# A change to a kernel

A Trainium2 kernel in Tile. Each change is traced through the code before it is run; then its result is given, and at the end why.

## The inputs

From the reference program:

~~~python
D_MODEL = 1024
BATCH = 1
SEQ = 256
DEPTH = 2
MLA_HEADS = 8
MLA_NOPE = 64
MLA_ROPE = 32
MLA_QK = MLA_NOPE + MLA_ROPE
MLA_V = 64
Q_LORA = 384
KV_LORA = 256
ROPE_THETA = 10000.0
Q_BLOCK = 128
MLA_WIDTH = MLA_HEADS * MLA_V
HG_HEADS = 4
HG_DK = 128
HG_DV = 128
HG_CHUNK = 32
HG_KW = HG_HEADS * HG_DK
HG_WIDTH = HG_HEADS * HG_DV
D_FF = -(-8 * D_MODEL // (3 * 256)) * 256
NORM_EPS = 1e-6
IN_SPLITS = (Q_LORA, KV_LORA, MLA_ROPE, HG_KW, HG_KW, HG_WIDTH, HG_WIDTH, D_MODEL, D_MODEL)
D_IN = sum(IN_SPLITS)
kernel_name = "hybrid_mla_hgrn2_gated_merge"
_drawn_inputs = setup_inputs
def setup_inputs(seed: int = 0) -> dict:
    key = jax.random.key(seed)
    ks = jax.random.split(key, 20)
    def w(k, shape, fan_in):
        return jax.random.normal(k, shape, jnp.float32) * fan_in ** -0.5
    def gain(k, shape):
        return 1.0 + 0.02 * jax.random.normal(k, shape, jnp.float32)
    L = DEPTH
    return {
        "x": jax.random.normal(ks[0], (BATCH, SEQ, D_MODEL), jnp.float32),
        "norm_mix": gain(ks[1], (L, D_MODEL)),
        "w_in": w(ks[2], (L, D_MODEL, D_IN), D_MODEL),
        "mla_norm_cq": gain(ks[3], (L, Q_LORA)),
        "mla_w_uq": w(ks[4], (L, Q_LORA, MLA_HEADS * MLA_QK), Q_LORA),
        "mla_norm_ckv": gain(ks[5], (L, KV_LORA)),
        "mla_w_ukv": w(ks[6], (L, KV_LORA, MLA_HEADS * (MLA_NOPE + MLA_V)), KV_LORA),
        "mla_q_norm": gain(ks[7], (L, MLA_QK)),
        "mla_k_norm": gain(ks[8], (L, MLA_QK)),
        "hg_lb_logits": 0.5 * jax.random.normal(ks[9], (L, HG_KW), jnp.float32),
        "hg_out_norm": gain(ks[10], (L, HG_DV)),
        "w_proj_a": w(ks[11], (L, MLA_WIDTH, D_MODEL), MLA_WIDTH),
        "w_proj_b": w(ks[12], (L, HG_WIDTH, D_MODEL), HG_WIDTH),
        "w_out": w(ks[13], (L, D_MODEL, D_MODEL), D_MODEL),
        "norm_ffn": gain(ks[14], (L, D_MODEL)),
        "w_gate": w(ks[15], (L, D_MODEL, D_FF), D_MODEL),
        "w_up": w(ks[16], (L, D_MODEL, D_FF), D_MODEL),
        "w_down": w(ks[17], (L, D_FF, D_MODEL), D_FF),
    }
def setup_inputs(seed=0):
    import zlib
    import numpy as np
    out = dict(_drawn_inputs(seed))
    spreads = {}
    factors = {'mla_norm_cq': 8.0,
     'mla_norm_ckv': 8.0,
     'mla_q_norm': 8.0,
     'mla_k_norm': 8.0,
     'hg_out_norm': 5.457}
    for name, (base, spread) in spreads.items():
        noise = np.random.default_rng([zlib.crc32(name.encode()), seed]).standard_normal(out[name].shape)
        drawn = base * np.exp(spread * noise) if base else spread * noise
        out[name] = __import__('jax').numpy.asarray(drawn.astype(out[name].dtype))
    for name, factor in factors.items():
        out[name] = (out[name] * factor).astype(out[name].dtype)
    return out
~~~

## The kernel

This version passes the check below. Parts that the changes do not touch are left out, as marked.

~~~python
from contextlib import ExitStack
import numpy as np
import concourse.bass as bass
import concourse.tile as tile
from concourse import mybir
# ... lines 6 to 12 stand in the diff
P = 128
T = 256
TT = T // P
D = 1024
KD = D // P
L = 2
NH, NOPE, ROPE, VD = 8, 64, 32, 64
QK = NOPE + ROPE
QL, KVL = 384, 256
HH = 4
DFF = 2816
KF = DFF // P
EPS = 1e-6
SCALE = QK ** -0.5
LEVELS = [1, 2, 4, 8, 16, 32, 64]
# ... lines 28 to 39 stand in the diff
    plan += [(f"gu{i}", 2048) for i in range(KF)]
    plan += [(f"dn{i}", 2048) for i in range(11)]
    return plan
PLAN = chunk_plan()
OFFS = {}
# ... lines 45 to 48 left out
WTOT = _o
# ... lines 50 to 59 left out
def trunk(ctx: ExitStack, tc: tile.TileContext, x_in, w_in, vec_in, gqk_in, cst_in, msk_in, out):
    nc = tc.nc
    V, S, G, PE = nc.vector, nc.scalar, nc.gpsimd, nc.tensor
    cp = ctx.enter_context(tc.tile_pool(name="cp", bufs=1))
    stage = ctx.enter_context(tc.tile_pool(name="stage", bufs=3))
# ... lines 65 to 72 stand in the diff
    nxt = [0]
    def load(upto):
        while nxt[0] < min(upto, len(order)):
            l, n, w = order[nxt[0]]
            st = stage.tile([P, WMAX], F32, name="st")
            o = OFFS[n]
            nc.sync.dma_start(st[:, :w], w_in[l, :, o:o + w])
# ... lines 80 to 89 stand in the diff
    def weights(l, n):
        i = order.index((l, n, dict(PLAN)[n]))
        load(i + 2)
        return ready.pop((l, n))
    xT = cp.tile([P, KD, T], F32, name="xT")
    vec = cp.tile([P, L, NV], F32, name="vec")
    nc.sync.dma_start(vec, vec_in)
# ... lines 97 to 112 stand in the diff
        G.tensor_tensor(out_, in_, nhalf[:, :n], ALU.pow)
    l0 = vec[:, 0, V_LB:V_LB + HH]
    l1 = vec[:, 1, V_LB:V_LB + HH]
    lbt = cp.tile([P, 6, HH], F32, name="lbt")
    V.tensor_tensor(lbt[:, 0], l0, l1, ALU.max)
    V.tensor_tensor(lbt[:, 1], l0, lbt[:, 0], ALU.subtract)
    V.tensor_tensor(lbt[:, 2], l1, lbt[:, 0], ALU.subtract)
    S.activation(lbt[:, 1:3], lbt[:, 1:3], AF.Exp)
    V.tensor_tensor(lbt[:, 3], lbt[:, 1], lbt[:, 2], ALU.add)
    V.reciprocal(lbt[:, 3], lbt[:, 3])
    V.tensor_tensor(lbt[:, 1], lbt[:, 1], lbt[:, 3], ALU.mult)
    V.tensor_tensor(lbt[:, 2], lbt[:, 2], lbt[:, 3], ALU.mult)
    V.tensor_tensor(lbt[:, 5], lbt[:, 1], lbt[:, 2], ALU.add)
    lbm = cp.tile([P, L, HH], F32, name="lbm")
    V.tensor_tensor(lbt[:, 4], lbt[:, 1], lbt[:, 1], ALU.subtract)
    V.tensor_tensor(lbt[:, 5], lbt[:, 5], lbt[:, 1], ALU.subtract)
    V.tensor_scalar(lbt[:, 4:6], lbt[:, 4:6], 0.0, None, ALU.max)
    V.tensor_scalar(lbm, lbt[:, 4:6], -1.0, 1.0, ALU.mult, ALU.add)
    AT = cp.tile([P, HH * TT, P], F32, name="AT")
    G.memset(AT, 0.0)
    def bc(ap, shape):
        return ap.broadcast_to(shape)
    def split(hi, lo, src, scale=None):
        if scale is None:
            S.copy(hi, src)
            V.tensor_tensor(lo, src, hi.bitcast(F32), ALU.subtract)
        else:
            S.activation(hi, src, AF.Copy if isinstance(scale, float) else AF.Identity, scale=scale)
            V.scalar_tensor_tensor(lo, src, scale, hi.bitcast(F32), ALU.mult, ALU.subtract)
    def mm3(ps, pairs):
        n = len(pairs)
        for i, ((ah, al), (bh, bl)) in enumerate(pairs):
            PE.matmul(ps, ah, bh, start=i == 0, stop=False)
# ... lines 146 to 154 stand in the diff
        return [p[:, 0:1] for p in ps]
    def norm_in(l, col):
        xh = lay.tile([P, KD, T], F32R, name="xh")
        xl = lay.tile([P, KD, T], F32R, name="xl")
        for k in range(KD):
            split(xh[:, k], xl[:, k], xT[:, k], vec[:, l, col + k:col + k + 1])
        ss = token_stats(xT, KD, "x")
        ms = wk.tile([P, TT], F32, name="ms")
        for t in range(TT):
# ... lines 164 to 173 stand in the diff
        return xh, xl, r, rb
    for l in range(L):
        xh, xl, r, rb = norm_in(l, V_MIX)
        xs = [(xh[:, k], xl[:, k]) for k in range(KD)]
# ... lines 178 to 184 stand in the diff
            W = weights(l, f"t{ci}")
            tiles = T_CHUNKS[ci]
            ps = acc.tile([P, 2, T], F32, name="acc")
            for j in range(len(tiles)):
                o = j * KD * P
                mm3(ps[:, j], [(W(o + k * P, P), xs[k]) for k in range(KD)])
            n = len(tiles)
            a = tiles[0]
            rbb = bc(rb.unsqueeze(1), [P, n, T])
            for lo, hi, dst in ((0, 5, cq), (5, 9, hf), (9, 13, hq), (13, 17, sg)):
                if lo <= a < hi:
# ... lines 196 to 202 stand in the diff
            tchunk(ci)
        ch = mixp.tile([P, 5, T], F32R, tag="B", name="ch")
        cl = mixp.tile([P, 5, T], F32R, tag="C", name="cl")
        for k in range(5):
            split(ch[:, k], cl[:, k], cq[:, k], vec[:, l, V_CQ + k:V_CQ + k + 1])
        lat = []
        for a, n, d in ((0, 3, QL), (3, 2, KVL)):
            ss = token_stats(cq[:, a:a + n], n, f"c{a}")
            ms = mixp.tile([P, TT], F32, name=f"msc{a}")
            for t in range(TT):
                V.tensor_scalar(ms[:, t:t + 1], ss[t], 1.0 / d, EPS, ALU.mult, ALU.add)
            rc = mixp.tile([P, TT], F32, name=f"rc{a}")
            power(rc, ms)
            rc2 = mixp.tile([P, TT], F32, name=f"rcs{a}")
            V.reciprocal(rc2, ms)
# ... lines 218 to 228 stand in the diff
            V.tensor_scalar(kk[:, h], kk[:, h], lbm[:, l, h:h + 1], None, ALU.mult)
            V.tensor_scalar(ff[:, h], kk[:, h], -1.0, 1.0, ALU.mult, ALU.add)
        def level_scores(h, b):
            ps = hgp.tile([P, 512], F32, name="hgp")
            pv = ps.rearrange("p (i n c) -> p i n c", i=HH * TT, n=64 // h)
            for hd in range(HH):
                for t in range(TT):
                    rhs = hq[:, hd, t * P:(t + 1) * P].rearrange("p (n u c) -> p n u c", u=2, c=h)[:, :, 1]
                    PE.matmul(pv[:, hd * TT + t], kk[:, hd, t * P:(t + 1) * P], rhs, start=True, stop=True)
# ... lines 238 to 414 stand in the diff
                cols = slice(hd * P, (hd + 1) * P)
# ... lines 416 to 437 stand in the diff
            W = weights(l, f"proj{i}")
            for j in range(2):
                m = 2 * i + j
                ps = acc.tile([P, 2, T], F32, name="acc")
# ... lines 442 to 450 stand in the diff
            W = weights(l, f"out{i}")
            ps = acc.tile([P, 2, T], F32, name="acc")
            for j in range(2):
                o = j * KD * P
                mm3(ps[:, j], [(W(o + k * P, P), (yh[:, k], yl[:, k])) for k in range(KD)])
            V.tensor_tensor(xT[:, 2 * i:2 * i + 2], xT[:, 2 * i:2 * i + 2], ps, ALU.add)
        mixp.release()
        xh, xl, r, rb = norm_in(l, V_FFN)
        ffp = tc.alloc_tile_pool(name=f"ffn{l}", bufs=1)
        fh = ffp.tile([P, KF, T], F32R, tag="X", name="fh")
        fl = ffp.tile([P, KF, T], F32R, tag="Y", name="fl")
        for m in range(KF):
            W = weights(l, f"gu{m}")
            ps = acc.tile([P, 2, T], F32, name="acc")
# ... lines 465 to 476 stand in the diff
        for m in range(KD):
            ps = acc.tile([P, 2, T], F32, name="acc")
            pairs = []
            for k in range(KF):
                i = m * KF + k
                if cur is None or cur[0] != i // 16:
                    cur = (i // 16, weights(l, f"dn{i // 16}"))
                pairs.append((cur[1]((i % 16) * P, P), (fh[:, k], fl[:, k])))
            mm3(ps[:, 0], pairs)
            V.tensor_tensor(xT[:, m], xT[:, m], ps[:, 0], ALU.add)
# ... lines 487 to 489 left out
def _tiles(w, ks, ms):
    return w.reshape(ks, P, ms, P).transpose(1, 2, 0, 3)
def _pack(inp):
    f = lambda n: np.asarray(inp[n])
    W = np.empty((L, P, WTOT), np.float32)
# ... lines 495 to 497 left out
    def put(l, n, a):
        a = a.reshape(P, -1)
        W[l, :, OFFS[n]:OFFS[n] + a.shape[1]] = a
    for l in range(L):
        wi = w_in[l].reshape(KD, P, -1).transpose(1, 0, 2)
        for ci, tiles in enumerate(T_CHUNKS):
            put(l, f"t{ci}", np.stack([wi[:, :, T_TILES[i]:T_TILES[i] + P] for i in tiles], 1))
        put(l, "hia", wi[:, :, O_HI:O_HI + 272])
        put(l, "hib", np.concatenate([wi[:, :, O_HI + 272:O_HI + 512], wi[:, :, O_KPE:O_KPE + ROPE]], 2))
        for i in range(2):
            put(l, f"uq{i}", w_uq[l][:, 384 * i:384 * i + 384].reshape(3, P, 384).transpose(1, 0, 2))
        put(l, "ukv", w_ukv[l].reshape(2, P, 1024).transpose(1, 0, 2))
        ab = np.stack([_tiles(pa[l], 4, 8), _tiles(pb[l], 4, 8)], 2)
        o = _tiles(wo[l], KD, 8)
# ... lines 512 to 514 left out
        gu = np.stack([_tiles(wg[l], KD, KF), _tiles(wu[l], KD, KF)], 2)
        for m in range(KF):
            put(l, f"gu{m}", gu[:, m])
        dn = _tiles(wd[l], KF, KD).reshape(P, KD * KF, P)
# ... lines 519 to 521 left out
    vec = np.stack([np.concatenate([cols(f(n)[l]) for n in ("norm_mix", "norm_ffn", "mla_norm_cq", "mla_norm_ckv", "hg_out_norm", "hg_lb_logits")], 1) for l in range(L)], 1)
    gqk = np.stack([f("mla_q_norm"), f("mla_k_norm")], 1)
    gqk = np.broadcast_to(gqk[None], (P, L, 2, QK))
    pos = np.arange(T, dtype=np.float32)
    inv = (np.float32(1.0) / np.power(np.float32(10000.0), np.arange(0, ROPE, 2, dtype=np.float32) / np.float32(ROPE))).astype(np.float32)
    ang = (pos[:, None] * inv[None, :]).astype(np.float64)
    co, si = np.cos(ang).astype(np.float32), np.sin(ang).astype(np.float32)
    cs = np.stack([np.concatenate([co, co], 1), np.concatenate([-si, si], 1)], 1)
# ... lines 530 to 536 stand in the diff
        t = i[(i // h) % 2 == 1]
# ... lines 538 to 544 stand in the diff
    import concourse.bacc as _bacc
    from concourse.bass_utils import run_bass_kernel_spmd as _run
    packed = {n: np.ascontiguousarray(a) for n, a in _pack(inputs).items()}
    nc = _bacc.Bacc("TRN2", target_bir_lowering=False, num_devices=1)
    arrays, args = {}, []
    for n, a in packed.items():
# ... lines 551 to 557 stand in the diff
    return np.ascontiguousarray(o.transpose(1, 0, 2).reshape(D, T).T)[None]
~~~

## The check

Each version is built for the chip and then run in the instruction-level simulator with its race detector on. The run must end, and the outputs must be finite and agree with the reference within bounds. A version can fail by a data race, a semaphore race, a deadlock, NaN or inf, wrong values, a read of memory that it has not written, or a refusal by the build. The simulator fills memory that was never written with NaN and refuses most reads of bytes that still belong to an earlier tile. Tile gives a tile its slot at its first write; tiles of one tag take their slots in the order in which the code first writes them, while other ready work may be reordered; a deadlock over slots is found when the kernel is built.

## Change 1, to the kernel above

~~~diff
--- before.py
+++ after.py
@@ -6,7 +6,7 @@
 from concourse._compat import with_exitstack
 F32 = mybir.dt.float32
 F32R = mybir.dt.float32r
-U32 = mybir.dt.uint32
+U8 = mybir.dt.uint8
 AF = mybir.ActivationFunctionType
 ALU = mybir.AluOpType
 AX = mybir.AxisListType
@@ -28,12 +28,14 @@
 V_MIX, V_FFN, V_CQ, V_CKV, V_OUT, V_LB = 0, 8, 16, 19, 21, 22
 NV = 26
 WMAX = 2176
-SUB = {1024: 1024, 2048: 1024, 2176: 1088, 1152: 1152}
+SUB = {1024: 1024, 2048: 1024, 2176: 1088, 1152: 768}
 O_CQ, O_CKV, O_KPE, O_HQ, O_HF, O_HI, O_HG, O_GA, O_GB = 0, 384, 640, 672, 1184, 1696, 2208, 2720, 3744
 def chunk_plan():
     plan = [("t0", 1024)]
-    plan += [(f"t{i}", 2048) for i in range(1, 7)]
-    plan += [("hia", 2176), ("hib", 2176), ("uq0", 1152), ("uq1", 1152), ("ukv", 2048)]
+    plan += [(f"t{i}", 2048) for i in range(1, 3)]
+    plan += [("hib", 2176), ("ukv", 2048), ("uq0", 1152), ("uq1", 1152)]
+    plan += [(f"t{i}", 2048) for i in range(3, 7)]
+    plan += [("hia", 2176)]
     plan += [(f"t{i}", 2048) for i in range(7, 17)]
     plan += [(f"proj{i}", 2048) for i in range(4)]
     plan += [(f"out{i}", 2048) for i in range(4)]
@@ -65,8 +67,9 @@
     wsp = ctx.enter_context(tc.tile_pool(name="wsp", bufs=5))
     lay = ctx.enter_context(tc.tile_pool(name="lay", bufs=1))
     wk = ctx.enter_context(tc.tile_pool(name="wk", bufs=2))
-    acc = ctx.enter_context(tc.tile_pool(name="acc", bufs=3, space=bass.MemoryType.PSUM))
-    mis = ctx.enter_context(tc.tile_pool(name="mis", bufs=3, space=bass.MemoryType.PSUM))
+    acc = ctx.enter_context(tc.tile_pool(name="acc", bufs=2, space=bass.MemoryType.PSUM))
+    prj = ctx.enter_context(tc.tile_pool(name="prj", bufs=2, space=bass.MemoryType.PSUM))
+    trp = ctx.enter_context(tc.tile_pool(name="trp", bufs=2, space=bass.MemoryType.PSUM))
     hgp = ctx.enter_context(tc.tile_pool(name="hgp", bufs=2, space=bass.MemoryType.PSUM))
     order = [(l, n, w) for l in range(L) for n, w in PLAN]
     ready = {}
@@ -80,10 +83,11 @@
             sub = SUB[w]
             parts = []
             for c in range(0, w, sub):
-                wh = wsp.tile([P, 1152], F32R, name="wh")
-                wl = wsp.tile([P, 1152], F32R, name="wl")
-                S.copy(wh[:, :sub], st[:, c:c + sub])
-                V.tensor_tensor(wl[:, :sub], st[:, c:c + sub], wh[:, :sub].bitcast(F32), ALU.subtract)
+                wh = wsp.tile([P, 1088], F32R, name="wh")
+                wl = wsp.tile([P, 1088], F32R, name="wl")
+                n_ = min(sub, w - c)
+                S.copy(wh[:, :n_], st[:, c:c + n_])
+                V.tensor_tensor(wl[:, :n_], st[:, c:c + n_], wh[:, :n_].bitcast(F32), ALU.subtract)
                 parts.append((wh, wl))
             ready[(l, n)] = lambda o, m, parts=parts, sub=sub: tuple(t[:, o % sub:o % sub + m] for t in parts[o // sub])
             nxt[0] += 1
@@ -97,16 +101,16 @@
     for q in range(4):
         nc.sync.dma_start(xT[:, 2 * q:2 * q + 2], x_in[:, 2 * q:2 * q + 2])
     load(1)
-    cst = cp.tile([P, 4 * P + TT * 2 * ROPE], F32, name="cst")
+    cst = cp.tile([P, 3 * P + 8 + TT * 2 * ROPE], F32, name="cst")
     nc.sync.dma_start(cst, cst_in)
     ident = cst[:, 0:P]
     ones = cst[:, P:2 * P]
     cmask = cst[:, 2 * P:3 * P]
-    nhalf = cst[:, 3 * P:4 * P]
-    cs = cst[:, 4 * P:].rearrange("p (t c r) -> p t c r", t=TT, c=2)
+    nhalf = cst[:, 3 * P:3 * P + 8]
+    cs = cst[:, 3 * P + 8:].rearrange("p (t c r) -> p t c r", t=TT, c=2)
     gqk = cp.tile([P, L, 2, QK], F32, name="gqk")
     nc.sync.dma_start(gqk, gqk_in)
-    msk = cp.tile([P, 8 * 64 + P], U32, name="msk")
+    msk = cp.tile([P, 8 * 64 + P], U8, name="msk")
     nc.sync.dma_start(msk, msk_in)
     def power(out_, in_):
         n = in_.shape[-1]
@@ -146,9 +150,9 @@
             PE.matmul(ps, ah, bl, start=False, stop=False)
             PE.matmul(ps, al, bh, start=False, stop=i == n - 1)
     def token_stats(src, kt, name):
-        ps = [mis.tile([P, 512], F32, name="mis") for _ in range(TT)]
+        ps = [prj.tile([P, 512], F32, name="prj") for _ in range(TT)]
         for k in range(kt):
-            sq = wk.tile([P, T], F32, tag="w1", bufs=4, name="sq")
+            sq = wk.tile([P, T], F32, tag="w1", bufs=3, name="sq")
             S.activation(sq, src[:, k], AF.Square)
             for t in range(TT):
                 PE.matmul(ps[t][:, 0:1], sq[:, t * P:(t + 1) * P], ones[:, 0:1], start=k == 0, stop=k == kt - 1)
@@ -164,10 +168,10 @@
             V.tensor_scalar(ms[:, t:t + 1], ss[t], 1.0 / D, EPS, ALU.mult, ALU.add)
         r = lay.tile([P, TT], F32, name="r")
         power(r, ms)
-        dg = wk.tile([P, TT, P], F32, name="dg", bufs=1)
+        dg = wk.tile([P, TT, P], F32, tag="gs", name="dg")
         for t in range(TT):
             V.tensor_scalar(dg[:, t], ident, r[:, t:t + 1], None, ALU.mult)
-        ps = mis.tile([P, 512], F32, name="mis")
+        ps = prj.tile([P, 512], F32, name="prj")
         PE.matmul(ps[:, :T], ones, dg.rearrange("p t c -> p (t c)"), start=True, stop=True)
         rb = lay.tile([P, T], F32, name="rb")
         S.copy(rb, ps[:, :T])
@@ -178,7 +182,7 @@
         mixp = tc.alloc_tile_pool(name=f"mix{l}", bufs=1)
         cq = mixp.tile([P, 5, T], F32, tag="A", name="cq")
         hf = mixp.tile([P, HH, T], F32, tag="H", name="hf")
-        hq = mixp.tile([P, HH, T], F32, name="hq")
+        hq = mixp.tile([P, HH, T], F32, tag="Q", name="hq")
         sg = mixp.tile([P, HH, T], F32, name="sg")
         gab = mixp.tile([P, KD, 2, T], F32, name="gab")
         def tchunk(ci):
@@ -196,7 +200,7 @@
                     V.tensor_tensor(dst[:, a - lo:a - lo + n], ps[:, :n], rbb, ALU.mult)
             if a >= 17:
                 m = (a - 17) // 2
-                g = wk.tile([P, 2, T], F32, tag="w2", bufs=4, name="gs")
+                g = wk.tile([P, 2, T], F32, name="gs", bufs=2)
                 V.tensor_tensor(g, ps, rbb, ALU.mult)
                 S.activation(gab[:, m], g, AF.Tanh, scale=0.5)
         for ci in range(3):
@@ -218,11 +222,171 @@
             V.tensor_scalar(rc2, rc2, 1.0 / QK, None, ALU.mult)
             lat.append((rc, rc2))
         (rcq, rcq2), (rckv, rckv2) = lat
-        for ci in range(3, 7):
-            tchunk(ci)
+        hv = mixp.tile([P, TT, HH * P], F32, name="hv")
+        kpe = mixp.tile([P, TT, ROPE], F32, name="kpe")
+        def hchunk(ci):
+            n = 272
+            W = weights(l, "hia" if ci == 0 else "hib")
+            for t in range(TT):
+                ps = acc.tile([P, 512], F32, name="acc")
+                tok = slice(t * P, (t + 1) * P)
+                mm3(ps[:, :n], [((xh[:, k, tok], xl[:, k, tok]), W(k * n, n)) for k in range(KD)])
+                nv = n if ci == 0 else 512 - n
+                if ci == 1:
+                    S.activation(kpe[:, t], ps[:, nv:n], AF.Identity, scale=r[:, t:t + 1])
+                S.activation(hv[:, t, ci * n:ci * n + nv], ps[:, :nv], AF.Identity, scale=r[:, t:t + 1])
+        gq = gqk[:, l, 0]
+        gk = gqk[:, l, 1]
+        gn = mixp.tile([P, NOPE], F32, name="gn")
+        G.tensor_tensor(gn, gq[:, :NOPE], gk[:, :NOPE], ALU.mult)
+        rope = mixp.tile([P, 2, TT, 2, ROPE], F32, name="rope")
+        HR = ROPE // 2
+        for s, g in ((0, gq), (1, gk)):
+            for t in range(TT):
+                G.tensor_tensor(rope[:, s, t, 0], cs[:, t, 0], g[:, NOPE:], ALU.mult)
+                G.tensor_tensor(rope[:, s, t, 1, :HR], cs[:, t, 1, :HR], g[:, NOPE + HR:], ALU.mult)
+                G.tensor_tensor(rope[:, s, t, 1, HR:], cs[:, t, 1, HR:], g[:, NOPE:NOPE + HR], ALU.mult)
+        hchunk(1)
+        qT = mixp.tile([QK, NH, T], F32, tag="F", name="qT")
+        kT = mixp.tile([QK, NH, T], F32, tag="G", name="kT")
+        av = mixp.tile([P, TT, NH, VD], F32, name="av")
+        kro = []
+        for t in range(TT):
+            kr = mixp.tile([P, ROPE], F32, name=f"kr{t}")
+            krs = wk.tile([P, ROPE], F32, name="krs")
+            sspe = wk.tile([P, 1], F32, name="sspe")
+            S.activation(krs, kpe[:, t], AF.Square, accum_out=sspe)
+            mpe = mixp.tile([P, 1], F32, name=f"mpe{t}")
+            V.tensor_scalar(mpe, sspe, 1.0 / QK, EPS, ALU.mult, ALU.add)
+            G.tensor_tensor(kr, kpe[:, t], rope[:, 1, t, 0], ALU.mult)
+            krt = wk.tile([P, ROPE], F32, name="krt")
+            G.tensor_tensor(krt[:, :HR], kpe[:, t, HR:], rope[:, 1, t, 1, :HR], ALU.mult)
+            G.tensor_tensor(krt[:, HR:], kpe[:, t, :HR], rope[:, 1, t, 1, HR:], ALU.mult)
+            G.tensor_tensor(kr, kr, krt, ALU.add)
+            kro.append((kr, mpe))
+        def heads_T(dst, src, t, i):
+            ps = trp.tile([P, 512], F32, name="trp")
+            for h in range(4):
+                PE.transpose(ps[:QK, h * P:(h + 1) * P], src[:, h], ident)
+            S.copy(dst[:, 4 * i:4 * i + 4, t * P:(t + 1) * P], ps[:QK].rearrange("p (h c) -> p h c", h=4))
+        def keys(W, t, i):
+            kr, mpe = kro[t]
+            tok = slice(t * P, (t + 1) * P)
+            ps = prj.tile([P, 512], F32, name="prj")
+            mm3(ps, [((ch[:, 3 + k, tok], cl[:, 3 + k, tok]), W(k * 1024 + i * 512, 512)) for k in range(2)])
+            pv = ps.rearrange("p (h d) -> p h d", d=NOPE + VD)
+            hs = slice(4 * i, 4 * i + 4)
+            s2 = wk.tile([P, 4, QK], F32, name="s2")
+            kh = wk.tile([P, 4, QK], F32, tag="qk", bufs=4, name="kh")
+            S.copy(kh[:, :, :NOPE], pv[:, :, :NOPE])
+            S.activation(av[:, t, hs], pv[:, :, NOPE:], AF.Identity, scale=rckv[:, t:t + 1])
+            G.tensor_tensor(s2[:, :, :NOPE], kh[:, :, :NOPE], kh[:, :, :NOPE], ALU.mult)
+            mk = wk.tile([P, 4], F32, name="mk")
+            V.tensor_reduce(mk, s2[:, :, :NOPE], AX.X, ALU.add)
+            V.tensor_scalar(mk, mk, rckv2[:, t:t + 1], mpe, ALU.mult, ALU.add)
+            rk = wk.tile([P, 4], F32, name="rk")
+            power(rk, mk)
+            rkc = wk.tile([P, 4], F32, name="rkc")
+            V.tensor_scalar(rkc, rk, rckv[:, t:t + 1], None, ALU.mult)
+            V.tensor_tensor(kh[:, :, :NOPE], kh[:, :, :NOPE], bc(rkc.unsqueeze(2), [P, 4, NOPE]), ALU.mult)
+            G.tensor_tensor(kh[:, :, NOPE:], bc(kr.unsqueeze(1), [P, 4, ROPE]), bc(rk.unsqueeze(2), [P, 4, ROPE]), ALU.mult)
+            return lambda: heads_T(kT, kh, t, i)
+        ssq = mixp.tile([P, TT, NH], F32, name="ssq")
+        def queries(W, t, i):
+            tok = slice(t * P, (t + 1) * P)
+            ps = prj.tile([P, 512], F32, name="prj")
+            mm3(ps[:, :384], [((ch[:, k, tok], cl[:, k, tok]), W(k * 384, 384)) for k in range(3)])
+            pv = ps[:, :384].rearrange("p (h d) -> p h d", d=QK)
+            hs = slice(4 * i, 4 * i + 4)
+            s2 = wk.tile([P, 4, QK], F32, name="s2")
+            qh = wk.tile([P, 4, QK], F32, tag="qk", bufs=4, name="qh")
+            S.activation(s2, pv, AF.Square)
+            V.tensor_tensor(qh[:, :, :NOPE], pv[:, :, :NOPE], bc(gn.unsqueeze(1), [P, 4, NOPE]), ALU.mult)
+            V.tensor_tensor(qh[:, :, NOPE:], pv[:, :, NOPE:], bc(rope[:, 0, t, 0].unsqueeze(1), [P, 4, ROPE]), ALU.mult)
+            sw = wk.tile([P, 4, ROPE], F32, name="sw")
+            V.tensor_tensor(sw[:, :, :HR], pv[:, :, NOPE + HR:], bc(rope[:, 0, t, 1, :HR].unsqueeze(1), [P, 4, HR]), ALU.mult)
+            V.tensor_tensor(sw[:, :, HR:], pv[:, :, NOPE:NOPE + HR], bc(rope[:, 0, t, 1, HR:].unsqueeze(1), [P, 4, HR]), ALU.mult)
+            V.tensor_reduce(ssq[:, t, hs], s2, AX.X, ALU.add)
+            G.tensor_tensor(qh[:, :, NOPE:], qh[:, :, NOPE:], sw, ALU.add)
+            return lambda: heads_T(qT, qh, t, i)
+        later = []
+        W = weights(l, "ukv")
+        for t, i in ((0, 0), (0, 1), (1, 0), (1, 1)):
+            later.append(keys(W, t, i))
+            if len(later) > 2:
+                later.pop(0)()
+        for i in range(2):
+            W = weights(l, f"uq{i}")
+            for t in range(TT):
+                later.append(queries(W, t, i))
+                later.pop(0)()
+        while later:
+            later.pop(0)()
+        sc = mixp.tile([P, TT, NH], F32, name="sc")
+        nsc = mixp.tile([P, TT, NH], F32, name="nsc")
+        for t in range(TT):
+            mq = wk.tile([P, NH], F32, name="mq")
+            V.tensor_scalar(mq, ssq[:, t], rcq2[:, t:t + 1], EPS, ALU.mult, ALU.add)
+            power(sc[:, t], mq)
+            V.tensor_scalar(sc[:, t], sc[:, t], rcq[:, t:t + 1], SCALE, ALU.mult, ALU.mult)
+            V.tensor_scalar(nsc[:, t], sc[:, t], -1.0, None, ALU.mult)
+        ah = mixp.tile([P, 4, T], F32R, tag="B", name="ah")
+        al = mixp.tile([P, 4, T], F32R, tag="C", name="al")
+        def scores(t, h0, hb):
+            ns = (t + 1) * P
+            ps = prj.tile([P, 512], F32, name="prj")
+            pv = ps.rearrange("p (h s) -> p h s", s=ns)
+            for h in range(hb):
+                PE.matmul(pv[:, h], qT[:, h0 + h, t * P:(t + 1) * P], kT[:, h0 + h, :ns], start=True, stop=True)
+            V.tensor_tensor(pv[:, :, t * P:], pv[:, :, t * P:], bc(cmask.unsqueeze(1), [P, hb, P]), ALU.add)
+            mx = wk.tile([P, 4], F32, name="mx")
+            V.tensor_reduce(mx[:, :hb], pv, AX.X, ALU.max)
+            nb = wk.tile([P, 4], F32, name="nb")
+            V.tensor_tensor(nb[:, :hb], mx[:, :hb], nsc[:, t, h0:h0 + hb], ALU.mult)
+            pr = wk.tile([P, 512], F32, name="pr")
+            sm = wk.tile([P, 4], F32, name="sm")
+            prv = pr.rearrange("p (h s) -> p h s", s=ns)
+            for h in range(hb):
+                S.activation(prv[:, h], pv[:, h], AF.Exp, bias=nb[:, h:h + 1], scale=sc[:, t, h0 + h:h0 + h + 1], accum_out=sm[:, h:h + 1])
+            return pr, sm
+        def values(t, h0, hb, pr, sm, on):
+            pt = trp.tile([P, 512], F32, name="trp")
+            for c in range(4):
+                PE.transpose(pt[:, c * P:(c + 1) * P], pr[:, c * P:(c + 1) * P], ident)
+            pT = wk.tile([P, 4, P], F32, name="pT")
+            S.copy(pT, pt.rearrange("p (c s) -> p c s", c=4))
+            po = trp.tile([P, 512], F32, name="trp")
+            for h in range(hb):
+                for s in range(t + 1):
+                    PE.matmul(po[:, h * VD:(h + 1) * VD], pT[:, h * (t + 1) + s], av[:, s, h0 + h], start=s == 0, stop=s == t)
+            rs = wk.tile([P, 4], F32, name="rs")
+            V.reciprocal(rs[:, :hb], sm[:, :hb])
+            V.tensor_tensor(on[:, h0:h0 + hb], po[:, :hb * VD].rearrange("p (h d) -> p h d", d=VD), bc(rs[:, :hb].unsqueeze(2), [P, hb, VD]), ALU.mult)
+        def attn_out(t, on):
+            pt = trp.tile([P, 512], F32, name="trp")
+            onf = on.rearrange("p h d -> p (h d)")
+            for c in range(4):
+                PE.transpose(pt[:, c * P:(c + 1) * P], onf[:, c * P:(c + 1) * P], ident)
+            split(ah[:, :, t * P:(t + 1) * P], al[:, :, t * P:(t + 1) * P], pt.rearrange("p (c s) -> p c s", c=4))
+        def attention():
+            prev = None
+            for t in range(TT):
+                hb = 4 // (t + 1)
+                on = wk.tile([P, NH, VD], F32, name="on", bufs=1)
+                for h0 in range(0, NH, hb):
+                    cur = (t, h0, hb) + scores(t, h0, hb) + (on,)
+                    if prev:
+                        values(*prev)
+                        if prev[0] != t:
+                            attn_out(prev[0], prev[5])
+                    prev = cur
+                    yield
+            values(*prev)
+            attn_out(prev[0], prev[5])
+            yield
         kk = hf
         ff = mixp.tile([P, HH, T], F32, tag="A", name="ff")
-        for h in range(HH):
+        def gates(h):
             S.activation(kk[:, h], kk[:, h], AF.Exp)
             G.tensor_scalar(kk[:, h], kk[:, h], 1.0, None, ALU.add)
             V.reciprocal(kk[:, h], kk[:, h])
@@ -238,177 +402,10 @@
             ov = AT.rearrange("p i (n u c) -> p i n u c", u=2, c=h)[:, :, :, 1]
             mv = msk[:, b * 64:(b + 1) * 64].rearrange("p (n c) -> p n c", c=h)
             V.copy_predicated(ov, bc(mv.unsqueeze(1), [P, HH * TT, 64 // h, h]), pv)
-        for i in range(2):
-            ps = hgp.tile([P, 512], F32, name="hgp")
-            for hd in range(2):
-                for t in range(TT):
-                    c = hd * TT + t
-                    PE.matmul(ps[:, c * P:(c + 1) * P], kk[:, 2 * i + hd, t * P:(t + 1) * P], hq[:, 2 * i + hd, t * P:(t + 1) * P], start=True, stop=True)
-            V.copy_predicated(AT[:, 4 * i:4 * i + 4], bc(msk[:, 512:640].unsqueeze(1), [P, 4, P]), ps.rearrange("p (i c) -> p i c", i=4))
-        hqf = hq.rearrange("p h t -> p (h t)")
-        kkf = kk.rearrange("p h t -> p (h t)")
-        tot = ff.rearrange("p h t -> p (h t)")
-        V.tensor_tensor(hqf, hqf, tot, ALU.mult)
-        for b, h in enumerate(LEVELS):
-            level_scores(h, b)
-            n = HH * T // (2 * h)
-            tv = tot.rearrange("p (n u) -> p n u", u=2)
-            qv = hqf.rearrange("p (n u c) -> p n u c", u=2, c=h)[:, :, 1]
-            kv = kkf.rearrange("p (n u c) -> p n u c", u=2, c=h)[:, :, 0]
-            V.tensor_tensor(qv, qv, bc(tv[:, :, 0:1], [P, n, h]), ALU.mult)
-            G.tensor_tensor(kv, kv, bc(tv[:, :, 1:2], [P, n, h]), ALU.mult)
-            tn = mixp.tile([P, HH * T // 2], F32, tag="tot", name="tot")[:, :n] if b % 2 == 0 else ff.rearrange("p h t -> p (h t)")[:, :n]
-            G.tensor_tensor(tn, tv[:, :, 0], tv[:, :, 1], ALU.mult)
-            tot = tn
-        ps = hgp.tile([P, 512], F32, name="hgp")
-        for hd in range(HH):
-            PE.matmul(ps[:, hd * P:(hd + 1) * P], kk[:, hd, 0:P], hq[:, hd, P:2 * P], start=True, stop=True)
         ATo = mixp.tile([P, HH, P], F32, name="ATo")
-        S.copy(ATo, ps.rearrange("p (h c) -> p h c", h=HH))
-        hv = mixp.tile([P, TT, HH * P], F32, name="hv")
-        kpe = mixp.tile([P, TT, ROPE], F32, name="kpe")
-        n = 272
-        for ci in range(2):
-            W = weights(l, "hia" if ci == 0 else "hib")
-            for t in range(TT):
-                ps = acc.tile([P, 512], F32, name="acc")
-                tok = slice(t * P, (t + 1) * P)
-                mm3(ps[:, :n], [((xh[:, k, tok], xl[:, k, tok]), W(k * n, n)) for k in range(KD)])
-                nv = n if ci == 0 else 512 - n
-                S.activation(hv[:, t, ci * n:ci * n + nv], ps[:, :nv], AF.Identity, scale=r[:, t:t + 1])
-                if ci == 1:
-                    S.activation(kpe[:, t], ps[:, nv:n], AF.Identity, scale=r[:, t:t + 1])
-        gq = gqk[:, l, 0]
-        gk = gqk[:, l, 1]
-        gn = mixp.tile([P, NOPE], F32, name="gn")
-        G.tensor_tensor(gn, gq[:, :NOPE], gk[:, :NOPE], ALU.mult)
-        rope = mixp.tile([P, 2, TT, 2, ROPE], F32, name="rope")
-        HR = ROPE // 2
-        for s, g in ((0, gq), (1, gk)):
-            for t in range(TT):
-                G.tensor_tensor(rope[:, s, t, 0], cs[:, t, 0], g[:, NOPE:], ALU.mult)
-                G.tensor_tensor(rope[:, s, t, 1, :HR], cs[:, t, 1, :HR], g[:, NOPE + HR:], ALU.mult)
-                G.tensor_tensor(rope[:, s, t, 1, HR:], cs[:, t, 1, HR:], g[:, NOPE:NOPE + HR], ALU.mult)
-        qh = mixp.tile([P, TT, NH, QK], F32, tag="D", name="qh")
-        ssq = mixp.tile([P, TT, NH], F32, name="ssq")
-        for i in range(2):
-            W = weights(l, f"uq{i}")
-            for t in range(TT):
-                tok = slice(t * P, (t + 1) * P)
-                ps = mis.tile([P, 512], F32, name="mis")
-                mm3(ps[:, :384], [((ch[:, k, tok], cl[:, k, tok]), W(k * 384, 384)) for k in range(3)])
-                pv = ps[:, :384].rearrange("p (h d) -> p h d", d=QK)
-                hs = slice(4 * i, 4 * i + 4)
-                s2 = wk.tile([P, 4, QK], F32, tag="w2", bufs=4, name="s2")
-                S.activation(s2, pv, AF.Square)
-                V.tensor_reduce(ssq[:, t, hs], s2, AX.X, ALU.add)
-                V.tensor_tensor(qh[:, t, hs, :NOPE], pv[:, :, :NOPE], bc(gn.unsqueeze(1), [P, 4, NOPE]), ALU.mult)
-                V.tensor_tensor(qh[:, t, hs, NOPE:], pv[:, :, NOPE:], bc(rope[:, 0, t, 0].unsqueeze(1), [P, 4, ROPE]), ALU.mult)
-                sw = wk.tile([P, 4, ROPE], F32, name="sw", bufs=2)
-                V.tensor_tensor(sw[:, :, :HR], pv[:, :, NOPE + HR:], bc(rope[:, 0, t, 1, :HR].unsqueeze(1), [P, 4, HR]), ALU.mult)
-                V.tensor_tensor(sw[:, :, HR:], pv[:, :, NOPE:NOPE + HR], bc(rope[:, 0, t, 1, HR:].unsqueeze(1), [P, 4, HR]), ALU.mult)
-                G.tensor_tensor(qh[:, t, hs, NOPE:], qh[:, t, hs, NOPE:], sw, ALU.add)
-        sc = mixp.tile([P, TT, NH], F32, name="sc")
-        nsc = mixp.tile([P, TT, NH], F32, name="nsc")
-        for t in range(TT):
-            mq = wk.tile([P, NH], F32, name="mq")
-            V.tensor_scalar(mq, ssq[:, t], rcq2[:, t:t + 1], EPS, ALU.mult, ALU.add)
-            power(sc[:, t], mq)
-            V.tensor_scalar(sc[:, t], sc[:, t], rcq[:, t:t + 1], SCALE, ALU.mult, ALU.mult)
-            V.tensor_scalar(nsc[:, t], sc[:, t], -1.0, None, ALU.mult)
-        kh = mixp.tile([P, TT, NH, QK], F32, tag="E", name="kh")
-        av = mixp.tile([P, TT, NH, VD], F32, name="av")
-        ssk = mixp.tile([P, TT, NH], F32, name="ssk")
-        W = weights(l, "ukv")
-        for t in range(TT):
-            tok = slice(t * P, (t + 1) * P)
-            kr = wk.tile([P, ROPE], F32, name="kr")
-            krs = wk.tile([P, ROPE], F32, name="krs")
-            sspe = wk.tile([P, 1], F32, name="sspe")
-            S.activation(krs, kpe[:, t], AF.Square, accum_out=sspe)
-            mpe = wk.tile([P, 1], F32, name="mpe")
-            V.tensor_scalar(mpe, sspe, 1.0 / QK, EPS, ALU.mult, ALU.add)
-            G.tensor_tensor(kr, kpe[:, t], rope[:, 1, t, 0], ALU.mult)
-            krt = wk.tile([P, ROPE], F32, name="krt")
-            G.tensor_tensor(krt[:, :HR], kpe[:, t, HR:], rope[:, 1, t, 1, :HR], ALU.mult)
-            G.tensor_tensor(krt[:, HR:], kpe[:, t, :HR], rope[:, 1, t, 1, HR:], ALU.mult)
-            G.tensor_tensor(kr, kr, krt, ALU.add)
-            for i in range(2):
-                ps = mis.tile([P, 512], F32, name="mis")
-                mm3(ps, [((ch[:, 3 + k, tok], cl[:, 3 + k, tok]), W(k * 1024 + i * 512, 512)) for k in range(2)])
-                pv = ps.rearrange("p (h d) -> p h d", d=NOPE + VD)
-                hs = slice(4 * i, 4 * i + 4)
-                s2 = wk.tile([P, 4, QK], F32, tag="w2", bufs=4, name="s2")
-                S.activation(s2[:, :, :NOPE], pv[:, :, :NOPE], AF.Square)
-                V.tensor_reduce(ssk[:, t, hs], s2[:, :, :NOPE], AX.X, ALU.add)
-                S.activation(av[:, t, hs], pv[:, :, NOPE:], AF.Identity, scale=rckv[:, t:t + 1])
-                mk = wk.tile([P, 4], F32, name="mk")
-                V.tensor_scalar(mk, ssk[:, t, hs], rckv2[:, t:t + 1], mpe, ALU.mult, ALU.add)
-                rk = wk.tile([P, 4], F32, name="rk")
-                power(rk, mk)
-                rkc = wk.tile([P, 4], F32, name="rkc")
-                V.tensor_scalar(rkc, rk, rckv[:, t:t + 1], None, ALU.mult)
-                V.tensor_tensor(kh[:, t, hs, :NOPE], pv[:, :, :NOPE], bc(rkc.unsqueeze(2), [P, 4, NOPE]), ALU.mult)
-                G.tensor_tensor(kh[:, t, hs, NOPE:], bc(kr.unsqueeze(1), [P, 4, ROPE]), bc(rk.unsqueeze(2), [P, 4, ROPE]), ALU.mult)
-        qT = mixp.tile([QK, NH, T], F32, tag="F", name="qT")
-        kT = mixp.tile([QK, NH, T], F32, tag="G", name="kT")
-        for t in range(TT):
-            for src, dst in ((qh, qT), (kh, kT)):
-                for i in range(2):
-                    ps = mis.tile([P, 512], F32, name="mis")
-                    for h in range(4):
-                        PE.transpose(ps[:QK, h * P:(h + 1) * P], src[:, t, 4 * i + h], ident)
-                    S.copy(dst[:, 4 * i:4 * i + 4, t * P:(t + 1) * P], ps[:QK].rearrange("p (h c) -> p h c", h=4))
-        ah = mixp.tile([P, 4, T], F32R, tag="B", name="ah")
-        al = mixp.tile([P, 4, T], F32R, tag="C", name="al")
-        for t in range(TT):
-            ns = (t + 1) * P
-            hb = 512 // ns
-            mx = wk.tile([P, NH], F32, name="mx")
-            sm = wk.tile([P, NH], F32, name="sm")
-            nb = wk.tile([P, NH], F32, name="nb")
-            po = mis.tile([P, 512], F32, name="mis")
-            for h0 in range(0, NH, hb):
-                ps = mis.tile([P, 512], F32, name="mis")
-                pv = ps.rearrange("p (h s) -> p h s", s=ns)
-                for h in range(hb):
-                    PE.matmul(pv[:, h], qT[:, h0 + h, t * P:(t + 1) * P], kT[:, h0 + h, :ns], start=True, stop=True)
-                hs = slice(h0, h0 + hb)
-                V.tensor_tensor(pv[:, :, t * P:], pv[:, :, t * P:], bc(cmask.unsqueeze(1), [P, hb, P]), ALU.add)
-                V.tensor_reduce(mx[:, hs], pv, AX.X, ALU.max)
-                V.tensor_tensor(nb[:, hs], mx[:, hs], nsc[:, t, hs], ALU.mult)
-                pr = wk.tile([P, 512], F32, tag="w2", bufs=4, name="pr")
-                prv = pr.rearrange("p (h s) -> p h s", s=ns)
-                for h in range(hb):
-                    S.activation(prv[:, h], pv[:, h], AF.Exp, bias=nb[:, h0 + h:h0 + h + 1], scale=sc[:, t, h0 + h:h0 + h + 1], accum_out=sm[:, h0 + h:h0 + h + 1])
-                pt = mis.tile([P, 512], F32, name="mis")
-                for c in range(4):
-                    PE.transpose(pt[:, c * P:(c + 1) * P], pr[:, c * P:(c + 1) * P], ident)
-                pT = wk.tile([P, 4, P], F32, tag="w2", bufs=4, name="pT")
-                S.copy(pT, pt.rearrange("p (c s) -> p c s", c=4))
-                for h in range(hb):
-                    for s in range(t + 1):
-                        PE.matmul(po[:, (h0 + h) * VD:(h0 + h + 1) * VD], pT[:, h * (t + 1) + s], av[:, s, h0 + h], start=s == 0, stop=s == t)
-            rs = wk.tile([P, NH], F32, name="rs")
-            V.reciprocal(rs, sm)
-            on = wk.tile([P, NH, VD], F32, tag="w2", bufs=4, name="on")
-            V.tensor_tensor(on, po.rearrange("p (h d) -> p h d", h=NH), bc(rs.unsqueeze(2), [P, NH, VD]), ALU.mult)
-            pt = mis.tile([P, 512], F32, name="mis")
-            onf = on.rearrange("p h d -> p (h d)")
-            for c in range(4):
-                PE.transpose(pt[:, c * P:(c + 1) * P], onf[:, c * P:(c + 1) * P], ident)
-            ptv = pt.rearrange("p (c s) -> p c s", c=4)
-            split(ah[:, :, t * P:(t + 1) * P], al[:, :, t * P:(t + 1) * P], ptv)
-        for ci in range(7, 9):
-            tchunk(ci)
-        for h in range(HH):
-            th = wk.tile([P, T], F32, tag="w1", bufs=4, name="thg")
-            S.activation(th, sg[:, h], AF.Tanh, scale=0.5)
-            V.scalar_tensor_tensor(sg[:, h], th, 1.0, sg[:, h], ALU.add, ALU.mult)
-        ob = mixp.tile([P, HH, T], F32, tag="D", name="ob")
-        bh = mixp.tile([P, HH, T], F32R, tag="E", name="bh")
+        bh = mixp.tile([P, HH, T], F32R, tag="H", name="bh")
         bl = mixp.tile([P, HH, T], F32R, tag="A", name="bl")
-        for t in range(TT):
+        def rec_out(t):
             tok = slice(t * P, (t + 1) * P)
             po = hgp.tile([P, 512], F32, name="hgp")
             for hd in range(HH):
@@ -416,22 +413,81 @@
                 if t == 1:
                     PE.matmul(po[:, cols], ATo[:, hd], hv[:, 0, cols], start=True, stop=False)
                 PE.matmul(po[:, cols], AT[:, hd * TT + t], hv[:, t, cols], start=t == 0, stop=True)
-            s3 = wk.tile([P, 512], F32, tag="w2", bufs=4, name="s3")
+            s3 = wk.tile([P, 512], F32, tag="w3", name="s3")
             S.activation(s3, po, AF.Square)
             so = wk.tile([P, HH], F32, name="so")
             V.tensor_reduce(so, s3.rearrange("p (h d) -> p h d", h=HH), AX.X, ALU.add)
             V.tensor_scalar(so, so, 1.0 / P, EPS, ALU.mult, ALU.add)
             ro = wk.tile([P, HH], F32, name="ro")
             power(ro, so)
-            ono = wk.tile([P, HH, P], F32, tag="w2", bufs=4, name="ono")
+            ono = wk.tile([P, HH, P], F32, tag="w3", name="ono")
             V.tensor_tensor(ono, po.rearrange("p (h d) -> p h d", h=HH), bc(ro.unsqueeze(2), [P, HH, P]), ALU.mult)
             pt = hgp.tile([P, 512], F32, name="hgp")
             for hd in range(HH):
                 PE.transpose(pt[:, hd * P:(hd + 1) * P], ono[:, hd], ident)
-            V.scalar_tensor_tensor(ob[:, :, tok], pt.rearrange("p (h c) -> p h c", h=HH), vec[:, l, V_OUT:V_OUT + 1], sg[:, :, tok], ALU.mult, ALU.mult)
-            split(bh[:, :, tok], bl[:, :, tok], ob[:, :, tok], 0.5)
-        for ci in range(9, 17):
+            ob = wk.tile([P, HH, P], F32, tag="w3", name="ob")
+            V.scalar_tensor_tensor(ob, pt.rearrange("p (h c) -> p h c", h=HH), vec[:, l, V_OUT:V_OUT + 1], sg[:, :, tok], ALU.mult, ALU.mult)
+            split(bh[:, :, tok], bl[:, :, tok], ob, 0.5)
+        def recurrence():
+            for i in range(2):
+                ps = hgp.tile([P, 512], F32, name="hgp")
+                for hd in range(2):
+                    for t in range(TT):
+                        c = hd * TT + t
+                        PE.matmul(ps[:, c * P:(c + 1) * P], kk[:, 2 * i + hd, t * P:(t + 1) * P], hq[:, 2 * i + hd, t * P:(t + 1) * P], start=True, stop=True)
+                V.copy_predicated(AT[:, 4 * i:4 * i + 4], bc(msk[:, 512:640].unsqueeze(1), [P, 4, P]), ps.rearrange("p (i c) -> p i c", i=4))
+            hqf = hq.rearrange("p h t -> p (h t)")
+            kkf = kk.rearrange("p h t -> p (h t)")
+            fff = ff.rearrange("p h t -> p (h t)")
+            tot = fff
+            V.tensor_tensor(hqf, hqf, tot, ALU.mult)
+            yield
+            for b, h in enumerate(LEVELS):
+                level_scores(h, b)
+                n = HH * T // (2 * h)
+                tv = tot.rearrange("p (n u) -> p n u", u=2)
+                qv = hqf.rearrange("p (n u c) -> p n u c", u=2, c=h)[:, :, 1]
+                kv = kkf.rearrange("p (n u c) -> p n u c", u=2, c=h)[:, :, 0]
+                V.tensor_tensor(qv, qv, bc(tv[:, :, 0:1], [P, n, h]), ALU.mult)
+                G.tensor_tensor(kv, kv, bc(tv[:, :, 1:2], [P, n, h]), ALU.mult)
+                tn = mixp.tile([P, HH * T // 2], F32, tag="tot", name="tot")[:, :n] if b % 2 == 0 else fff[:, :n]
+                G.tensor_tensor(tn, tv[:, :, 0], tv[:, :, 1], ALU.mult)
+                tot = tn
+                yield
+            ps = hgp.tile([P, 512], F32, name="hgp")
+            for hd in range(HH):
+                PE.matmul(ps[:, hd * P:(hd + 1) * P], kk[:, hd, 0:P], hq[:, hd, P:2 * P], start=True, stop=True)
+            S.copy(ATo, ps.rearrange("p (h c) -> p h c", h=HH))
+            yield
+            for t in range(TT):
+                rec_out(t)
+                yield
+        at = attention()
+        rec = recurrence()
+        next(at)
+        for ci in (3, 4):
             tchunk(ci)
+            for h in (2 * ci - 6, 2 * ci - 5):
+                gates(h)
+            next(at)
+        for ci in (5, 6):
+            tchunk(ci)
+            next(at)
+        for ci in [0] + list(range(7, 17)):
+            next(at, None)
+            next(rec, None)
+            if ci == 0:
+                hchunk(0)
+            else:
+                tchunk(ci)
+            if ci == 8:
+                for h in range(HH):
+                    th = wk.tile([P, T], F32, tag="w1", bufs=3, name="thg")
+                    S.activation(th, sg[:, h], AF.Tanh, scale=0.5)
+                    V.scalar_tensor_tensor(sg[:, h], th, 1.0, sg[:, h], ALU.add, ALU.mult)
+        for g in (at, rec):
+            for _ in g:
+                pass
         yh = mixp.tile([P, KD, T], F32R, tag="F", name="yh")
         yl = mixp.tile([P, KD, T], F32R, tag="G", name="yl")
         for i in range(4):
@@ -442,9 +498,9 @@
                 for s, (sh, sl) in enumerate(((ah, al), (bh, bl))):
                     o = (j * 2 + s) * 4 * P
                     mm3(ps[:, s], [(W(o + k * P, P), (sh[:, k], sl[:, k])) for k in range(4)])
-                g = wk.tile([P, 2, T], F32, tag="w2", bufs=4, name="gs")
+                g = wk.tile([P, 2, T], F32, name="gs", bufs=2)
                 V.scalar_tensor_tensor(g, gab[:, m], 1.0, ps, ALU.add, ALU.mult)
-                y = wk.tile([P, T], F32, tag="w1", bufs=4, name="y")
+                y = wk.tile([P, T], F32, tag="w1", bufs=3, name="y")
                 G.tensor_tensor(y, g[:, 0], g[:, 1], ALU.add)
                 split(yh[:, m], yl[:, m], y, 0.5)
         for i in range(4):
@@ -465,12 +521,12 @@
             for j in range(2):
                 o = j * KD * P
                 mm3(ps[:, j], [(W(o + k * P, P), (xh[:, k], xl[:, k])) for k in range(KD)])
-            g = wk.tile([P, 2, T], F32, tag="w2", bufs=4, name="gs")
+            g = wk.tile([P, 2, T], F32, name="gs", bufs=2)
             V.tensor_tensor(g, ps, bc(rb.unsqueeze(1), [P, 2, T]), ALU.mult)
-            th = wk.tile([P, T], F32, tag="w1", bufs=4, name="th")
+            th = wk.tile([P, T], F32, tag="w1", bufs=3, name="th")
             S.activation(th, g[:, 0], AF.Tanh, scale=0.5)
             V.scalar_tensor_tensor(th, th, 1.0, g[:, 0], ALU.add, ALU.mult)
-            hd = wk.tile([P, T], F32, tag="w1", bufs=4, name="hd")
+            hd = wk.tile([P, T], F32, tag="w1", bufs=3, name="hd")
             G.tensor_tensor(hd, th, g[:, 1], ALU.mult)
             split(fh[:, m], fl[:, m], hd, 0.5)
         cur = None
@@ -530,7 +586,7 @@
     cs = cs.reshape(TT, P, 2 * ROPE).transpose(1, 0, 2).reshape(P, -1)
     i = np.arange(P)
     cst = np.concatenate([
-        np.eye(P), np.ones((P, P)), np.where(i[:, None] >= i[None, :], 0.0, -1e30), np.full((P, P), -0.5), cs,
+        np.eye(P), np.ones((P, P)), np.where(i[:, None] >= i[None, :], 0.0, -1e30), np.full((P, 8), -0.5), cs,
     ], 1).astype(np.float32)
     msk = []
     for h in LEVELS:
@@ -538,7 +594,7 @@
         msk.append((i[:, None] // (2 * h) == t[None, :] // (2 * h)) & ((i[:, None] // h) % 2 == 0))
     msk.append(np.zeros((P, 64), bool))
     msk.append(np.eye(P, dtype=bool))
-    msk = np.concatenate(msk, 1).astype(np.uint32)
+    msk = np.concatenate(msk, 1).astype(np.uint8)
     x = f("x")[0].T.reshape(KD, P, T).transpose(1, 0, 2)
     return {"x": x, "w": W, "vec": vec, "gqk": gqk, "cst": cst, "msk": msk}
 def kernel(**inputs):
@@ -551,7 +607,7 @@
         arrays[f"in_{n}_dram"] = a
         args.append(nc.dram_tensor(f"in_{n}_dram", a.shape, mybir.dt.from_np(a.dtype), kind="ExternalInput").ap())
     args.append(nc.dram_tensor("out_0_dram", (P, KD, T), F32, kind="ExternalOutput").ap())
-    with tile.TileContext(nc) as tc:
+    with tile.TileContext(nc, linearize=True) as tc:
         trunk(tc, *args)
     r = _run(nc, [arrays], core_ids=[0])
     o = np.asarray(r.results[0]["out_0_dram"])
~~~

### Trace

1. Hunks in order.
   - `U32` becomes `U8`, the dtype of `msk`.
   - `SUB[1152]` becomes 768, and `chunk_plan` moves hib, ukv, uq0 and uq1 before t3, while hia stays after t6.
   - PSUM pool `mis` (3 banks) becomes `prj` (2) and `trp` (2); `acc` drops to 2.
   - `wh`/`wl` become 1088 wide with `n_`.
   - `nhalf` shrinks to 8 columns, and `cs` moves.
   - Tag `w1` goes to 3 bufs; `dg` joins tag `gs`.
   - Attention and recurrence are rewritten as generators interleaved with `tchunk`.
   - `bh` moves to tag H, and `ob` to wk tag `w3`.
   - The packer follows in `cst` and `msk`.
   - `TileContext(nc, linearize=True)` is new.

2. Weight indexing. For uq, the parts start at 0 (768 wide) and 768 (`n_` = 384). `W(k * 384, 384)` gives offsets 0, 384, 768, hence part 0 at 0 and 384, and part 1 at 0. For hib, `W(k * 272, 272)`, sub 1088: k=3 ends at 1088 and k=4 opens part 1. For ukv, offsets 0, 512, 1024 and 1536 stay inside 1024-wide parts. Indices agree.

3. Is the plan order the use order? Calls run t0–t2, `hchunk(1)` (hib), ukv, uq0, uq1, t3–t6, `hchunk(0)` (hia), t7–t16, proj, out. The plan matches, and every `ready.pop` finds its key, since `load(i + 2)` has loaded it.

4. PSUM banks: each tile is 2 KiB, 2+2+2+2 = 8 banks. `token_stats` holds both `prj` slots; `norm_in` takes a third only after the `ms` reads, so it gets one back. In `values`, `pt` is copied to `pT` before `po` is first written, so two `trp` slots suffice. `rec_out` holds `po` and `pt` in two `hgp` slots.

5. SBUF in bytes per partition.
   - cp: xT 8192, vec 224, cst 2080, gqk 1536, msk 640, lbt 96, lbm 32, AT 4096 = 16896.
   - stage 3·8704 = 26112; wsp 10·4352 = 43520; lay 8192·2 + 32 + 1024 = 17440.
   - mixp: A 5120, H, Q and sg 12288, gab 16384, B and C 10240, small norms 192, hv 4096, kpe, gn and rope 1536, F and G 16384, av 4096, kr, mpe, ssq, sc and nsc 512, ATo 2048, tot 2048 = 74944.
   - wk: w1 3072, gs 4096, s2 3072, qk 6144, sw 1024, pr 4096, pT 4096, on 2048, w3 4096, smaller tiles 1280 = 33024.
   
   The total is 211936. The Trainium skill's SBUF page leaves about 208 KiB usable, 212992 bytes, so it fits by 1056 on that figure.

6. Generator counts. `attention` yields 2 (t=0, hb=4) + 4 (t=1, hb=2) + 1 = 7. The calls are 1, then 2 in (3, 4), 2 in (5, 6), and 2 more in the long loop, where `next(at, None)` guards exhaustion. `recurrence` yields 1 + 7 + 1 + 2 = 11, and the long loop has 11 trips. Its first trip comes after gates 0–3 and t5, t6, so `kk`, `ff` and `hq` are written. `hchunk(0)` fills the rest of `hv` on trip 0; `rec_out` reads it on trips 9 and 10. The tanh of `sg` is on trip 2, before `rec_out`. The producers precede the readers.

7. Tag reuse. `ff` replaces `cq` in A after `token_stats` and `split` have read it. `bl` replaces `ff` after level 6, whose reads of `ff[:n]` are its last. `bh` replaces `hf` in H after the `ATo` matmul. `ah`/`al` replace `ch`/`cl` after the last query projection. `yh`/`yl` replace `qT`/`kT` after attention ends. In `later`, at most three `qk` tiles live before a pop, against four slots. `pr` has two: current and previous. `on` with one slot: at t=1 its first write follows `attn_out` of t=0. None of these needs a slot held by a reader issued later.

8. Operands. GpSimd's `s2` product reads `kh` in SBUF, not `pv`, in keeping with its lack of a PSUM port. `power` uses `nhalf[:, :n]` with n of 2, 4 or 8, inside 8 columns. `cst` width 3·128+8+128 = 520 agrees on both sides. The uint8 mask keeps the same zeros and ones, and its dtype matches the host array; the Trainium skill does not say which mask dtypes this op takes.

9. What does `linearize=True` remove? Its name says program order, in place of the scheduler's freedom to move ready work. Every place that leaned on reordering therefore needs a second look, `weights` most of all: `load(i + 2)` writes the current and the next chunk. In `gu`, the matmuls of chunk m follow their `weights` call at once. Live parts are two of m and two of m+1: four, under `bufs=5`.

10. The down projection differs. `pairs.append(...)` only collects; `mm3(ps[:, 0], pairs)` comes after all 22 k. For m=0, i runs 0–21. At i=0, `weights(l, "dn0")` ensures dn0 and dn1 are written. At i=16, `weights(l, "dn1")` runs `load` through dn2. Each chunk is 2048 wide with sub 1024, so two `wh` and two `wl` parts. Before the first `mm3` instruction, program order therefore contains writes of dn0 p0, p1, dn1 p0, p1, dn2 p0, p1: six `wh` tiles on one tag with five slots.

11. Can one of the six be released earlier? dn0 p0 holds tiles 0–7; its last readers are the matmuls for k=0–7 of m=0, inside that later `mm3`. dn0 p1 (8–15) and dn1 p0 (16–23) are likewise first read by matmuls there. gu21's parts are already read out, so five slots are available, and the sixth, dn2 p1, needs dn0 p0 freed. `S.copy(wh[:, :n_], ...)` for dn2 p1 waits for a matmul that stands after it in program order.

12. Did the old kernel have the same six? Yes, with the same five slots and the same loop, but there the scheduler could issue the ready matmuls over dn0 before that copy: their operands dn0 and `fh`/`fl` need nothing from dn2. With order fixed, the matmuls cannot pass the copy, and the copy cannot get its slot. m=2 is worse: i=44–65 spans dn2, dn3 and dn4, and `weights` of dn4 loads dn5, seven live parts.

13. How far does this depend on the flag? Were it to fix only each engine's own order, ACT's copy could wait for PE while PE consumed dn0, and no cycle would arise. The definition of the flag is not printed; a full linear order is its plain reading.

14. Weighing: spaces, indices, generators and tag hand-overs close. The slot cycle in layer 0's down projection is on every schedule that keeps program order, and slot allocation meets it at build time, before any value is computed. The forecast is a deadlock over `wh` slots, with the flag's exact meaning as the remaining doubt.

Verdict before the run: it deadlocks (chance of passing: 21 in 100).

### Result

The version deadlocked.

~~~text
DeadlockException: Deadlock detected!
Tile wh_4178 (needed by I-4180, InstTensorCopy from kernel.py::89) is waiting for a slot of tag 'wh' (without tag= or offset=, a tile's tag is its name) of pool 'wsp' (bufs=5); all of that tag's slots are held by wh_4095, wh_4099, wh_4164, wh_4168, wh_4174.
If the tiles on a line above must be live at the same time, raise bufs= for their tag or give some of them another tag.
  line 610, in kernel: with tile.TileContext(nc, linearize=True) as tc:
~~~

## Trying a fix

Steps 10 to 12 found it: the held tiles wh_4095 to wh_4174 are dn0's two parts, dn1's two and dn2's first; wh_4178, needed by I-4180 at line 89, is dn2's second. Each k's matmuls must precede the next `weights` call; more `bufs` would need seven.

~~~diff
--- before.py
+++ after.py
@@ -533,11 +533,12 @@
         for m in range(KD):
             ps = acc.tile([P, 2, T], F32, name="acc")
-            pairs = []
             for k in range(KF):
                 i = m * KF + k
                 if cur is None or cur[0] != i // 16:
                     cur = (i // 16, weights(l, f"dn{i // 16}"))
-                pairs.append((cur[1]((i % 16) * P, P), (fh[:, k], fl[:, k])))
-            mm3(ps[:, 0], pairs)
+                dwh, dwl = cur[1]((i % 16) * P, P)
+                PE.matmul(ps[:, 0], dwh, fh[:, k], start=k == 0, stop=False)
+                PE.matmul(ps[:, 0], dwh, fl[:, k], start=False, stop=False)
+                PE.matmul(ps[:, 0], dwl, fh[:, k], start=False, stop=k == KF - 1)
             V.tensor_tensor(xT[:, m], xT[:, m], ps[:, 0], ALU.add)
             if l == L - 1:
~~~

Before each `weights` call of the down projection, every matmul over the previous chunk now stands earlier in program order. Two parts of the current chunk and two of the next make four live tiles against five slots. The 66 products per m keep their order and their start and stop flags. Layer 1 repeats layer 0's order, so slots should close. The uint8 mask and the thin SBUF margin were not yet tested by a completed run and remain the risk. Chance of passing: 84 in 100.

The patched version passed the check.

The run confirms that the down projection's slot cycle is gone and that no second fault stood behind it; the patched version was not run on a chip. The patch cures the fault: the same 66 products per m run in the same order, now issued before the next `weights` call. It gives up no part of the change and keeps `linearize=True` and `bufs=5`. The printed code shows no second loop that collects operands across `weights` calls.

## Why change 1 failed

The deciding rule, from the message and the code, is that a slot is freed only after its tile's last access, read or write, which for these tiles is a read. `linearize=True` evidently holds the instructions to written order, so a reader written after the write that needs its slot can never free it. Under `TileContext(nc)` the same loop was protected, because the scheduler could issue ready matmuls ahead of the copy.

On a chip. The build stops while the instructions are being ordered, so no program exists and nothing reaches a chip.

The trace in hindsight. Steps 10 and 11 decided it, and the run of the patched version bears them out with the flag left in place. The recount of step 12 holds: seven live parts for m=2 (dn2 p1, then both parts of dn3, dn4 and dn5).

Steps 9, 12 and 13 rested on a reading of the flag, whose definition is not printed. The deadlock and the pass after a mere change of written order both fit that reading. The order of gates after t3 and t4 in step 6 rests on `T_CHUNKS`, which is left out.

To carry over. When a change fixes instruction order, as `linearize=True` does here, take for every prefetch loop each first write of a tile, count that tile and the earlier tiles of its tag whose last access, read or write, is that same instruction or stands later in written order, and compare the largest count with `bufs`. Loops that collect operands first and issue the matmuls afterwards are a likely place to find too many.
